# A change to a kernel

A Trainium2 kernel in raw Bass. Each change is traced through the code before it is run; then its result is given, and at the end why.

## The inputs

From the reference program:

~~~python
D_MODEL = 1024
BATCH = 1
SEQ = 512
DEPTH = 1
HEAD_DIM = 64
N_HEADS_TOTAL = D_MODEL // HEAD_DIM
A_HEADS = N_HEADS_TOTAL // 4
B_HEADS = 3 * N_HEADS_TOTAL // 8
C_HEADS = N_HEADS_TOTAL - A_HEADS - B_HEADS
C_KV_HEADS = 2
C_GROUP = C_HEADS // C_KV_HEADS
A_QK_DIM = HEAD_DIM // 2
A_V_DIM = HEAD_DIM
MOBA_BLOCK = 256
MOBA_TOPK = 3
MOBA_QCHUNK = 32
WINDOW = 128
DENSE_QBLOCK = 128
ALIBI_MAX = 8.0
A_Q_W = A_HEADS * 2 * A_QK_DIM
A_K_W = A_HEADS * 2 * A_QK_DIM
A_V_W = A_HEADS * A_V_DIM
B_W = B_HEADS * HEAD_DIM
C_Q_W = C_HEADS * HEAD_DIM
C_KV_W = C_KV_HEADS * HEAD_DIM
IN_WIDTH = A_Q_W + A_K_W + A_V_W + 3 * B_W + C_Q_W + 2 * C_KV_W
MIX_WIDTH = A_V_W + B_W + C_Q_W
PEER_HEADS = 8
PEER_NKEYS = 128
PEER_N = PEER_NKEYS * PEER_NKEYS
PEER_TOPK = 16
PEER_QDIM = 256
PEER_CHUNK = 128
N_MOD = 6
EPS = 1e-6
kernel_name = "hymba_diff_moba_swa_peer_adaln"
_drawn_inputs = setup_inputs
def setup_inputs(seed: int = 0) -> dict:
    key = jax.random.key(seed)
    ks = jax.random.split(key, 20)
    f32 = jnp.float32
    D = D_MODEL
    def nrm(k, shape, scale):
        return jax.random.normal(k, shape, f32) * scale
    return {
        "x": nrm(ks[0], (BATCH, SEQ, D), 1.0),
        "c": nrm(ks[1], (BATCH, D), 1.0),
        "norm1_g": 1.0 + nrm(ks[2], (DEPTH, D), 0.02),
        "norm2_g": 1.0 + nrm(ks[3], (DEPTH, D), 0.02),
        "w_ada": nrm(ks[4], (DEPTH, D, N_MOD * D), 0.5 * D ** -0.5),
        "b_ada": nrm(ks[5], (DEPTH, N_MOD * D), 0.02),
        "w_in": nrm(ks[6], (DEPTH, D, IN_WIDTH), D ** -0.5),
        "w_out": nrm(ks[7], (DEPTH, MIX_WIDTH, D), MIX_WIDTH ** -0.5),
        "lam_q1": nrm(ks[8], (DEPTH, A_QK_DIM), 0.1),
        "lam_k1": nrm(ks[9], (DEPTH, A_QK_DIM), 0.1),
        "lam_q2": nrm(ks[10], (DEPTH, A_QK_DIM), 0.1),
        "lam_k2": nrm(ks[11], (DEPTH, A_QK_DIM), 0.1),
        "subln_g": 1.0 + nrm(ks[12], (DEPTH, A_V_DIM), 0.02),
        "sinks": nrm(ks[13], (DEPTH, C_HEADS), 0.5),
        "peer_wq": nrm(ks[14], (DEPTH, D, PEER_HEADS * PEER_QDIM), D ** -0.5),
        "peer_keys": nrm(ks[15], (DEPTH, PEER_HEADS, 2, PEER_NKEYS, PEER_QDIM // 2), (PEER_QDIM // 2) ** -0.5),
        "peer_u": nrm(ks[16], (DEPTH, PEER_N, D), D ** -0.5),
        "peer_v": nrm(ks[17], (DEPTH, PEER_N, D), (PEER_HEADS * PEER_TOPK) ** -0.5),
        "final_g": 1.0 + nrm(ks[18], (D,), 0.02),
    }
def setup_inputs(seed=0):
    import zlib
    import numpy as np
    out = dict(_drawn_inputs(seed))
    spreads = {}
    factors = {'norm1_g': 8.0,
     'norm2_g': 8.0,
     'b_ada': 3.997,
     'lam_q1': 64.0,
     'lam_k1': 64.0,
     'lam_q2': 6.187,
     'lam_k2': 8.0,
     'subln_g': 8.0,
     'sinks': 64.0,
     'peer_wq': 3.691,
     'peer_keys': 3.719,
     'peer_u': 4.102,
     'peer_v': 3.717,
     'final_g': 8.142}
    for name, (base, spread) in spreads.items():
        noise = np.random.default_rng([zlib.crc32(name.encode()), seed]).standard_normal(out[name].shape)
        drawn = base * np.exp(spread * noise) if base else spread * noise
        out[name] = __import__('jax').numpy.asarray(drawn.astype(out[name].dtype))
    for name, factor in factors.items():
        out[name] = (out[name] * factor).astype(out[name].dtype)
    return out
~~~

## The kernel

This version passes the check below. Parts that the changes do not touch are left out, as marked.

~~~python
import numpy as np
import concourse.bass as bass
from concourse import mybir
from contextlib import ExitStack
P = 128
D, S = 1024, 512
KD = D // P
NT = S // P
HD = 64
NA, NB, NCH = 4, 6, 6
CG = NCH // 2
NHEADS = NA + NB + NCH
QK_TILES, V_COLS = 14, 768
IN_TILES = QK_TILES + V_COLS // P
PH, TOPK, NKEYS = 8, 16, 128
NCHUNK = NKEYS
GT = 1
DT = S - GT * P
GB = 32
AHEAD = 8
EPS = 1e-6
LAM_INIT = 0.8 - 0.6
MASKED = -1e30
SLOPES = [2.0 ** (-8.0 * n / NHEADS) for n in range(1, NHEADS + 1)]
def head_plan():
    plan = []
    for h in range(NA):
        maps = [(h // 2, 2 + h // 2, 64 * (h % 2) + 32 * m, 32) for m in range(2)]
        plan.append(("A", maps, 32 ** -0.5, SLOPES[NCH + h], h * HD, None))
    for h in range(NB):
        plan.append(("B", [(4 + h // 2, 7 + h // 2, 64 * (h % 2), 64)], 64 ** -0.5,
                     SLOPES[NCH + NA + h], 256 + h * HD, None))
    for h in range(NCH):
        kv = h // CG
        plan.append(("C", [(10 + h % CG, 13, 64 * kv, 64)], 64 ** -0.5, SLOPES[h], 640 + kv * HD, h))
    return plan
def peer_block_kernel(nc, x, c_col, norm1_col, w_ada, b_ada, w_in, w_out, lam_vecs, subln_row, sinks_row,
                      norm2_row, wq, keys_t, peer_u, peer_v, u_t, final_row, out):
    f32, u32, f32r = mybir.dt.float32, mybir.dt.uint32, mybir.dt.float32r
    ALU, ACT, AX = mybir.AluOpType, mybir.ActivationFunctionType, mybir.AxisListType.X
    ctx = ExitStack()
    with ctx:
        def sb(name, shape, dt=f32):
            return ctx.enter_context(nc.sbuf_tensor(name, shape, dt))
        def sem(name):
            return ctx.enter_context(nc.semaphore(name))
        base = -(-nc.sbuf_base // 32) * 32
        slab = sb("slab", [P, 184 * 256])
        def at(name, kib, shape, dt=f32):
            return nc.alloc_sbuf_tensor_at(name, shape, dt, offset=base + int(kib * 1024))
# ... lines 51 to 64 left out
        a_act = at("a_act", 20, [P, AHEAD, DT])
        y0 = at("y0", 32, [P, D])
        g_in = at("g_in", 36, [P, 2, DT // GB, 4, GB])
        cols = at("cols", 36, [P, 3, DT])
        v_raw = at("v_raw", 48, [P, 2, D])
# ... lines 70 to 76 left out
        g_out = [at("g_out0", 112, [P, P, GB]), at("g_out1", 140, [P, P, GB])]
        hot_j = at("hot_j", 128, [P, 2, 4, P])
        hot_i = at("hot_i", 132, [P, 2, 4, P])
# ... lines 80 to 102 left out
        MAPS = NA + NHEADS
# ... lines 104 to 118 left out
        iota16 = sb("iota16", [P, TOPK])
        iota_k = sb("iota_k", [P, NKEYS])
        stage = sb("stage", [P, 4], u32)
        four = sb("four", [P, 2, 4])
        dots = sb("dots", [P, 2])
        act_g = sb("act_g", [P, 2])
        wgt = sb("wgt", [P, 2])
        late = v_sb[:, :, :].rearrange("p t c -> p (t c)")
# ... lines 127 to 140 left out
        bank = {n: ctx.enter_context(nc.psum_tensor("bank_" + n, [P, 512], f32))
# ... lines 142 to 157 left out
        s_a1, s_hT, s_qk, s_v = sem("mod_cols_ready"), sem("hT_ready"), sem("qk_ready"), sem("v_ready")
# ... lines 159 to 166 left out
        s_stg, s_clear = sem("staged"), sem("slots_cleared")
        s_dot, s_dgelu, s_wgt, s_acc = sem("row_dots"), sem("row_gelus"), sem("row_weights"), sem("row_sums")
        s_hhi, s_hlo = sem("h_hi_ready"), sem("h_lo_ready")
        s_u, s_v = [sem("u_loaded0"), sem("u_loaded1")], [sem("v_loaded0"), sem("v_loaded1")]
        s_uhi, s_ulo, s_vhi, s_vlo = sem("u_hi_ready"), sem("u_lo_ready"), sem("v_hi_ready"), sem("v_lo_ready")
        s_a, s_gelu, s_pw, s_whi, s_w = sem("a_done"), sem("gelu_done"), sem("w_product"), sem("w_hi"), sem("w_ready")
        s_yv = sem("v_product_done")
        s_g = [sem("gates_loaded0"), sem("gates_loaded1")]
        s_four = sem("four_ready")
        s_j, s_i, s_gm, s_gt = sem("hot_j_ready"), sem("hot_i_ready"), sem("gates_made"), sem("gates_taken")
        s_gst = [sem("gates_stored0"), sem("gates_stored1")]
        s_x2, s_f2, s_fs, s_res = sem("x2_ready"), sem("x2_squares"), sem("x2_std"), sem("result_ready")
        gates = nc.dram_tensor("gates", [DT // GB, P, NCHUNK, GB], f32).ap()
        y_bank = [[bank["S0"], bank["S1"]], [bank["S2"], bank["T0"]], [bank["T1"], bank["G"]]]
        def after(eng, s, n):
            if isinstance(n, int) and n < 1:
                return
            eng.wait_ge(s, n)
        def within(i, last=NCHUNK - 1):
            return not isinstance(i, int) or i <= last
        def chunk_loop(eng, body, looped=(1, 14)):
            turns = NCHUNK // AHEAD
            for t in range(looped[0]):
                for c in range(AHEAD):
                    body(t * AHEAD + c, c)
            with eng.Fori(*looped) as t:
                for c in range(AHEAD):
                    body(t * AHEAD + c, c)
            for t in range(looped[1], turns):
                for c in range(AHEAD):
                    body(t * AHEAD + c, c)
        def over(i, c, n):
            return i // n if isinstance(i, int) else (i - c) // n + c // n
        def gate_blocks(eng, tile, body):
            if tile == 0:
                for b in range(4):
                    body(b, b % 2)
            else:
                with eng.Fori(2 * tile, 2 * tile + 2) as two:
                    for b in range(2):
                        body(2 * two + b, b)
        tally = {}
        def done(eng, ins, s):
            tally[s.name] = tally.get(s.name, 0) + 1
            ins.then_inc(s, 1)
            eng.wait_ge(s, tally[s.name])
        plan = head_plan()
        JOBS = [(i, j) for i in range(NT) for j in range(NHEADS)]
# ... lines 215 to 217 left out
        ADA_ORDER = [1, 0, 2, 4, 3, 5]
        ADA_HALVES = [(s, b) for s in ADA_ORDER for b in range(2)]
        N = len(JOBS)
        def key_tiles(i, j):
            return range(max(0, i - 1), i + 1) if plan[j][0] == "C" else range(i + 1)
        block = ctx.enter_context(nc.Block())
        @block.tensor
        def _(pe):
            def take(b, key):
                if fillings[b]:
                    pe.wait_ge(free[b], fillings[b])
                fillings[b] += 1
                turn[key] = (b, fillings[b])
                return bank[b]
            def emptied(key):
                b, n = turn[key]
                pe.wait_ge(free[b], n)
# ... lines 235 to 253 left out
            def mod_row(n):
                ps = take("G", ("row", n))
                pe.wait_ge(s_accd, n + 1)
                pe.matmul(ps[:, :], ones[:, :], mod_acc[:, n % 2, :], start=True, stop=False)
                pe.matmul(ps[:, :], ones[0:1, :], b_half[0:1, n % 2, :], start=False, stop=True)\
                    .then_inc(full["G"], 1)
# ... lines 260 to 286 left out
            def scores(J):
                i, j = JOBS[J]
                kt = key_tiles(i, j)
                for m, (qt, kk, part, rows) in enumerate(plan[j][1]):
                    b = f"S{maps_done[0] % 3}"
                    maps_done[0] += 1
                    ps = take(b, ("s", first_map[J] + m))
                    pe.matmul(ps[:, 0:len(kt) * P], qkT[part:part + rows, qt, i * P:i * P + P],
                              qkT[part:part + rows, kk, kt[0] * P:(kt[-1] + 1) * P],
                              start=True, stop=True).then_inc(full[b], 1)
            def transpose_probs(J):
                i, j = JOBS[J]
                b = f"T{J % 2}"
                ps = take(b, ("pT", J))
                if plan[j][0] == "A":
                    pe.wait_ge(s_comb, i * NA + j + 1)
                else:
                    pe.wait_ge(s_exp, first_map[J] + 1)
                for n, kt in enumerate(key_tiles(i, j)):
                    mm = pe.transpose(ps[:, n * P:n * P + P], Sb[:, first_map[J] % 4, n * P:n * P + P], ident[:, :])
                mm.then_inc(full[b], 1)
# ... lines 308 to 359 left out
            def key_scores(e):
                emptied(("q", e))
                for i in range(NT):
                    ps = take(kb[i], ("sc", e // 4, i)) if e % 4 == 0 else bank[kb[i]]
                    mm = pe.matmul(ps[:, (e % 4) * P:(e % 4) * P + P], qT[:, e % 3, i * P:i * P + P], keys[:, e, :],
                                   start=True, stop=True)
                    if e % 4 == 3:
                        mm.then_inc(full[kb[i]], 1)
                if e % 4 != 3:
                    mm.then_inc(s_qTu, 1)
# ... lines 370 to 381 left out
                if e >= 1:
                    key_scores(e - 1)
            key_scores(2 * PH - 1)
            def a_chunk(i, c):
                if not within(i):
                    return
                ps = bank[f"O{c % 2}"]
                after(pe, s_gelu, i - 1)
                pe.wait_ge(s_uhi, i + 1)
                pe.wait_ge(s_ulo, i + 1)
                q = c % 2
                for k in range(KD):
                    kk = slice(k * P, k * P + P)
                    pe.matmul(ps[:, 0:DT], u_hi[:, q, kk], h_hi[:, k, :], start=(k == 0), stop=False)
                    pe.matmul(ps[:, 0:DT], u_hi[:, q, kk], h_lo[:, k, :], start=False, stop=False)
                    mm = pe.matmul(ps[:, 0:DT], u_lo[:, q, kk], h_hi[:, k, :], start=False, stop=(k == KD - 1))
                mm.then_inc(s_a, 1)
            for i in range(NT):
                b, n = turn[("sc", 3, i)]
                pe.wait_ge(free[b], n)
            for k in range(KD):
                pe.wait_ge(s_hlo, k + 1)
                pe.wait_ge(s_hhi, k + 1)
            for i in range(AHEAD):
                a_chunk(i, i)
            for tile in range(NT - GT):
                ps = take("G", ("cols", tile))
                pe.wait_ge(s_idx, tile + 1)
                for n, m in enumerate((key_f[:, tile + GT, 0, :], key_f[:, tile + GT, 1, :], gate[:, tile + GT, :])):
                    mm = pe.transpose(ps[:, n * P:n * P + P], m, ident[:, :])
                mm.then_inc(full["G"], 1)
                def block_gates(tb, parity):
                    for b in range(GB // 4):
                        B = tb * (GB // 4) + b
                        ps = bank[f"T{b % 2}"]
                        after(pe, s_gt, B - 1)
                        pe.wait_ge(s_j, B + 1)
                        pe.wait_ge(s_i, B + 1)
                        for tok in range(4):
                            mm = pe.matmul(ps[:, tok * P:tok * P + P], hot_j[:, b % 2, tok, :], hot_i[:, b % 2, tok, :],
                                           start=True, stop=True)
                        mm.then_inc(s_gm, 1)
                gate_blocks(pe, tile, block_gates)
            emptied(("cols", NT - GT - 1))
            pe.wait_ge(s_gt, DT // 4)
            def v_chunk(i, c):
                pe.wait_ge(s_w, i + 1)
                pe.wait_ge(s_vlo, i + 1)
                q = c % 2
                first, last = isinstance(i, int) and i == 0, isinstance(i, int) and i == NCHUNK - 1
                for t in range(NT - GT):
                    tt = slice(t * P, t * P + P)
                    for n, (w, v) in enumerate(((w_hi, v_hi), (w_hi, v_lo), (w_lo, v_hi))):
                        for half in range(2):
                            mm = pe.matmul(y_bank[t][half][:, :], w[:, q, tt], v[:, q, half * 512:half * 512 + 512],
                                           start=(first and n == 0), stop=(last and n == 2))
                mm.then_inc(s_yv, 1)
            def both(i, c):
                v_chunk(i, c)
                a_chunk(i + AHEAD, c)
            chunk_loop(pe, both, (1, 15))
        def taken(eng, key):
            b, n = turn[key]
            eng.wait_ge(full[b], n)
            return bank[b]
        def emptied(eng, key):
            b, n = turn[key]
            eng.wait_ge(free[b], n)
        def half_used(eng, n):
            if n < 3:
                eng.wait_ge(s_modu, n + 1)
            else:
                taken(eng, "mod_cols" if n == 3 else ("row", n))
        def freeing(key):
            return free[turn[key][0]]
        def pv_done(eng, J):
            i, j = JOBS[J]
            if j % 8 == 7:
                taken(eng, ("o", i, j // 8))
            else:
                eng.wait_ge(s_pv, J + 1 - (J + 1) // 8)
        def map_bufs_free(eng, m):
            if m >= 4:
                J = max(a for a in range(N) if first_map[a] <= m - 4)
                taken(eng, ("pT", J))
        @block.sync
        def _(sp):
            def ada(n):
                s, b = ADA_HALVES[n]
                if n >= 2:
                    sp.wait_ge(s_accd, n - 1)
                    half_used(sp, n - 2)
                dst = ring_a[:, 4 * (n % 2):4 * (n % 2) + 4, :].rearrange("p a b -> p (a b)")
                at = s * D + b * 512
                sp.dma_start(dst.rearrange("p (k c) -> p k c", k=KD),
                             w_ada[:, at:at + 512].rearrange("(k p) c -> p k c", p=P)).then_inc(s_ada[n % 2], 16)
                sp.dma_start(b_half[0:1, n % 2, :], b_ada[0:1, at:at + 512]).then_inc(s_ada[n % 2], 16)
            def win(e):
                if e >= 8:
                    b, n = turn[("qk", e - 8)]
                    sp.wait_ge(full[b], n)
                sp.dma_start(ring_w[:, e % 8, :], w_in[e]).then_inc(s_win[e % 8], 16)
# ... lines 484 to 506 left out
            sp.dma_start(g1_row[:, :], final_row.partition_broadcast(P)).then_inc(s_fin, 16)
            def load_u(i, c):
                if within(i):
                    after(sp, s_ulo, i - 1)
                    sp.dma_start(u_raw[:, c % 2, :], u_t[bass.ds(i, 1)].rearrange("o p d -> p (o d)"))\
                      .then_inc(s_u[c % 2], 16)
            def load_v(i, c):
                if within(i):
                    after(sp, s_vlo, i - 1)
                    sp.dma_start(v_raw[:, c % 2, :], peer_v[bass.ds(i * P, P), :]).then_inc(s_v[c % 2], 16)
            def load_g(q, parity):
                if within(q, NCHUNK // 4 - 1):
                    after(sp, s_pw, 4 * (q - 1))
                    sp.dma_start(g_in[:, parity, :, :, :].rearrange("p b i t -> p b (i t)"),
                                 gates[:, :, bass.ds(4 * q, 4), :].rearrange("b p i t -> p b (i t)"))\
                      .then_inc(s_g[parity], 16)
            for e in (13, 14, 15):
                b, n = turn[("q", e)]
                sp.wait_ge(full[b], n)
            for i in range(AHEAD + 2):
                load_u(i, i)
            for tile in range(NT - GT):
                def store_gates(tb, parity):
                    sp.wait_ge(s_gt, (tb + 1) * (GB // 4))
                    sp.dma_start(gates[bass.ds(tb, 1)].rearrange("o p i t -> p (o i t)"),
                                 g_out[parity][:, :, :].rearrange("p i t -> p (i t)")).then_inc(s_gst[parity], 16)
                gate_blocks(sp, tile, store_gates)
            for parity in range(2):
                sp.wait_ge(s_gst[parity], 16 * (DT // GB // 2))
            sp.wait_ge(s_idx, NT)
            for q in range(2):
                load_g(q, q)
                load_v(q, q)
            def loads(i, c):
                load_v(i + 2, c)
                load_u(i + AHEAD + 2, c)
                if c % 4 == 3:
                    load_g(over(i, c, 4) + 2, c // 4)
            chunk_loop(sp, loads)
            for i in range(NT):
                sp.wait_ge(s_res, i + 1)
# ... lines 548 to 550 left out
        def _(pool):
# ... lines 552 to 567 left out
            for k in range(KD):
                emptied(pool, ("h2T", k))
                pool.wait_ge(s_hhi, k + 1)
                pool.tensor_tensor(h_lo[:, k, :], hT[:, k, GT * P:S], h_hi[:, k, :].bitcast(f32), ALU.subtract)\
                    .then_inc(s_hlo, 1)
            def split_u(i, c):
                if not within(i):
                    return
                pool.wait_ge(s_uhi, i + 1)
                pool.tensor_tensor(u_lo[:, c % 2, :], u_raw[:, c % 2, :], u_hi[:, c % 2, :].bitcast(f32),
                                   ALU.subtract).then_inc(s_ulo, 1)
            for i in range(AHEAD):
                split_u(i, i)
            for tile in range(NT - GT):
                emptied(pool, ("cols", tile))
                def hot_second(tb, parity):
                    for b in range(GB // 4):
                        B = tb * (GB // 4) + b
                        after(pool, s_gm, B - 1)
                        pool.sem_inc(s_clear, 1)
                        pool.tensor_copy(four[:, b % 2, :], cols[:, 1, bass.ds(tb * GB + 4 * b, 4)]).then_inc(s_four, 1)
                        pool.wait_ge(s_four, B + 1)
                        pool.sem_inc(s_clear, 1)
                        for tok in range(4):
                            ins = pool.tensor_scalar(hot_j[:, b % 2, tok, :], iota_k[:, :],
                                                     four[:, b % 2, tok:tok + 1], None, ALU.is_equal)
                        ins.then_inc(s_j, 1)
                gate_blocks(pool, tile, hot_second)
            def gather(n, c):
                if not within(n):
                    return
                if not isinstance(n, int) or n >= 4:
                    pool.wait_ge(s_dot, n - 3)
                    pool.sem_inc(s_clear, 1)
                    pool.wait_ge(s_acc, n - 3)
                    pool.sem_inc(s_clear, 1)
                pool.tensor_copy(stage[:, c % 4:c % 4 + 1], eidx[:, bass.ds(n, 1)]).then_inc(s_stg, 1)
                pool.wait_ge(s_stg, n + 1)
                pool.sem_inc(s_clear, 1)
                for table, slot in ((peer_u, 2 * (c % 4)), (peer_v, 2 * (c % 4) + 1)):
                    pool.indirect_dma_start(rows[slot][:, :], None, table[:, :],
                                            bass.IndirectOffsetOnAxis(stage[:, c % 4:c % 4 + 1], 0))\
                        .then_inc(s_got[slot], 16)
            pool.wait_ge(s_idx, NT)
            for parity in range(2):
                pool.wait_ge(s_gst[parity], 16 * (DT // GB // 2))
            gather(0, 0)
            gather(1, 1)
            def split_and_gather(i, c):
                split_u(i + AHEAD, c)
                gather(i + 2, c + 2)
            chunk_loop(pool, split_and_gather)
        @block.scalar
        def _(act):
# ... lines 622 to 657 left out
            def take_pT(J):
                n = len(key_tiles(*JOBS[J])) * P
                ps = taken(act, ("pT", J))
                if J >= 2:
                    pv_done(act, J - 2)
                act.activation(pT[:, J % 2, 0:n], ps[:, 0:n], ACT.Copy).then_inc(freeing(("pT", J)), 1)
# ... lines 664 to 688 left out
            def take_scores(g):
                for i in range(NT):
                    ps = taken(act, ("sc", g, i))
                    n = g * NT + i
                    if n >= 8:
                        act.wait_ge(s_scu, n - 7)
                    act.activation(sc[:, n % 8, :], ps[:, :], ACT.Copy).then_inc(freeing(("sc", g, i)), 1)
# ... lines 696 to 707 left out
            def u_high(i, c):
                if not within(i):
                    return
                after(act, s_a, i - 1)
                act.wait_ge(s_u[c % 2], 16 * (over(i, c, 2) + 1))
                act.activation(u_hi[:, c % 2, :], u_raw[:, c % 2, :], ACT.Copy).then_inc(s_uhi, 1)
            def v_high(i, c):
                if not within(i):
                    return
                after(act, s_yv, i - 1)
                act.wait_ge(s_v[c % 2], 16 * (over(i, c, 2) + 1))
                act.activation(v_hi[:, c % 2, :], v_raw[:, c % 2, :], ACT.Copy).then_inc(s_vhi, 1)
            def gelu(i, c):
                if not within(i):
                    return
                after(act, s_pw, i - AHEAD + 1)
                act.wait_ge(s_a, i + 1)
                act.activation(a_act[:, c % AHEAD, :], bank[f"O{c % 2}"][:, 0:DT], ACT.Gelu).then_inc(s_gelu, 1)
            u_high(0, 0)
            for i in range(AHEAD):
                u_high(i + 1, i + 1)
                gelu(i, i)
            for tile in range(NT - GT):
                act.wait_ge(s_gd, tile + 1)
                act.activation(gate[:, tile + GT, :], gate[:, tile + GT, :], ACT.Exp).then_inc(s_ge, 1)
                def take_gates(tb, parity):
                    for b in range(GB // 4):
                        B = tb * (GB // 4) + b
                        if b == 0:
                            after(act, s_gst[parity], 16 * over(tb, parity, 2))
                        act.wait_ge(s_gm, B + 1)
                        act.activation(g_out[parity][:, :, 4 * b:4 * b + 4].rearrange("p i t -> p t i"),
                                       bank[f"T{b % 2}"][:, :].rearrange("p (t i) -> p t i", t=4), ACT.Copy)\
                           .then_inc(s_gt, 1)
                gate_blocks(act, tile, take_gates)
            for tile in range(GT):
                act.wait_ge(s_gd, NT)
                act.activation(gate[:, tile, :], gate[:, tile, :], ACT.Exp).then_inc(s_ge, 1)
            for parity in range(2):
                act.wait_ge(s_gst[parity], 16 * (DT // GB // 2))
            v_high(0, 0)
            def parts(i, c):
                v_high(i + 1, c + 1)
                u_high(i + AHEAD + 1, c + 1)
                gelu(i + AHEAD, c)
                act.wait_ge(s_dot, i + 1)
                after(act, s_wgt, i - 1)
                act.activation(act_g[:, c % 2:c % 2 + 1], dots[:, c % 2:c % 2 + 1], ACT.Gelu).then_inc(s_dgelu, 1)
            chunk_loop(act, parts)
            act.wait_ge(s_f2, 1)
            act.activation(rstd[:, 2 * NT:3 * NT], ss[:, 2 * NT:3 * NT], ACT.Sqrt).then_inc(s_fs, 1)
        @block.vector
        def _(dve):
            def bcast(ap, shape):
                return ap.to_broadcast(shape)
# ... lines 763 to 796 left out
            def mod_row(n):
                ps = taken(dve, ("row", n))
                dst = {2: g1_row, 4: a2_row, 3: sh2_row, 5: g2_row}[ADA_HALVES[n][0]]
                at = slice(512 * ADA_HALVES[n][1], 512 * ADA_HALVES[n][1] + 512)
                if ADA_HALVES[n][0] == 4:
                    ins = dve.scalar_tensor_tensor(out=dst[:, at], in0=ps[:, :], scalar=1.0, in1=dst[:, at],
                                                   op0=ALU.add, op1=ALU.mult)
                else:
                    ins = dve.tensor_copy(dst[:, at], ps[:, :])
                ins.then_inc(freeing(("row", n)), 1)
# ... lines 807 to 884 left out
            def add_mixer(i):
                for half in range(2):
                    at = slice(512 * half, 512 * half + 512)
                    ps = taken(dve, ("y", i, half))
                    dve.tensor_tensor(mod_acc[:, half, :], ps[:, :], g1_row[:, at], ALU.mult)\
                       .then_inc(freeing(("y", i, half)), 1)
                    emptied(dve, ("y", i, half))
                    ins = dve.tensor_tensor(x_sb[:, i, at], x_sb[:, i, at], mod_acc[:, half, :], ALU.add)
                    done(dve, ins, s_x1 if half else s_dv)
# ... lines 894 to 961 left out
            HK = PH * TOPK
            def decode(i):
                pos = topp[:, i, :, :].rearrange("p h k -> p (h k)")
                done(dve, dve.tensor_scalar(side_u[:, 0, :], pos, 4, None, ALU.logical_shift_right), s_dv)
                done(dve, dve.tensor_scalar(side_u[:, 1, :], pos, 15, None, ALU.bitwise_and), s_dv)
                done(dve, dve.tensor_copy(side_f[:, :, :], side_u[:, :, :]), s_dv)
                done(dve, dve.tensor_copy(sif[:, :, :, :], si[:, i, :, :, :]), s_dv)
                for s in range(2):
                    hot = onehot.rearrange("p (a b) -> p a b", b=TOPK)
                    done(dve, dve.tensor_tensor(hot, iota16[:, :].unsqueeze(1).to_broadcast([P, HK, TOPK]),
                                                side_f[:, s, :].unsqueeze(2).to_broadcast([P, HK, TOPK]),
                                                ALU.is_equal), s_dv)
                    for h in range(PH):
                        hot = onehot.rearrange("p (h k a) -> p h k a", k=TOPK, a=TOPK)[:, h, :, :]
                        ins = dve.tensor_tensor(hot, hot, sif[:, h, s, :].unsqueeze(1).to_broadcast([P, TOPK, TOPK]),
                                                ALU.mult)
                        tally[s_dv.name] += 1
                        ins.then_inc(s_dv, 1)
                    dve.wait_ge(s_dv, tally[s_dv.name])
                    done(dve, dve.tensor_reduce(key_f[:, i, s, :], onehot.rearrange("p (a b) -> p a b", b=TOPK),
                                                AX, ALU.add), s_dv)
                if i < GT:
                    done(dve, dve.scalar_tensor_tensor(out=eidx[:, :], in0=key_f[:, i, 0, :], scalar=float(NKEYS),
                                                       in1=key_f[:, i, 1, :], op0=ALU.mult, op1=ALU.add), s_dv)
                gt = gate[:, i, :].rearrange("p (h k) -> p h k", k=TOPK)
                done(dve, dve.tensor_tensor(gt, topv[:, i, :, :], topv[:, i, :, 0:1].to_broadcast([P, PH, TOPK]),
                                            ALU.subtract), s_gd)
                dve.wait_ge(s_ge, tally[s_gd.name])
                done(dve, dve.tensor_reduce(gsum[:, :], gt, AX, ALU.add), s_dv)
                done(dve, dve.reciprocal(gsum[:, :], gsum[:, :]), s_dv)
                done(dve, dve.tensor_tensor(gt, gt, gsum[:, :].unsqueeze(2).to_broadcast([P, PH, TOPK]),
                                            ALU.mult), s_idx)
# ... lines 994 to 996 left out
            for tile in range(NT - GT):
                decode(tile + GT)
                ps = taken(dve, ("cols", tile))
                dve.tensor_copy(cols[:, :, tile * P:tile * P + P], ps[:, 0:3 * P].rearrange("p (a b) -> p a b", b=P))\
                   .then_inc(freeing(("cols", tile)), 1)
                emptied(dve, ("cols", tile))
                def hot_first(tb, parity):
                    for b in range(GB // 4):
                        B = tb * (GB // 4) + b
                        after(dve, s_gm, B - 1)
                        for tok in range(4):
                            n = tb * GB + 4 * b + tok
                            ins = dve.tensor_scalar(hot_i[:, b % 2, tok, :], iota_k[:, :], cols[:, 0, bass.ds(n, 1)],
                                                    cols[:, 2, bass.ds(n, 1)], ALU.is_equal, ALU.mult)
                        ins.then_inc(s_i, 1)
                gate_blocks(dve, tile, hot_first)
            for tile in range(GT):
                decode(tile)
            done(dve, dve.memset(y0[:, :], 0.0), s_dv)
            dve.wait_ge(s_gm, DT // 4)
            for parity in range(2):
                dve.wait_ge(s_gst[parity], 16 * (DT // GB // 2))
            def weigh(i, c):
                dve.wait_ge(s_g[(c // 4) % 2], 16 * (over(i, c, 8) + 1))
                dve.wait_ge(s_gelu, i + 1)
                dve.tensor_tensor(w_f[:, :].rearrange("p (b t) -> p b t", t=GB),
                                  a_act[:, c, :].rearrange("p (b t) -> p b t", t=GB),
                                  g_in[:, (c // 4) % 2, :, c % 4, :], ALU.mult).then_inc(s_pw, 1)
                dve.wait_ge(s_pw, i + 1)
                after(dve, s_yv, i - 1)
                dve.tensor_copy(w_hi[:, c % 2, :], w_f[:, :]).then_inc(s_whi, 1)
                dve.wait_ge(s_whi, i + 1)
                dve.tensor_tensor(w_lo[:, c % 2, :], w_f[:, :], w_hi[:, c % 2, :].bitcast(f32), ALU.subtract)\
                   .then_inc(s_w, 1)
                dve.wait_ge(s_w, i + 1)
            def row_sum(n, c):
                q = slice(c % 2, c % 2 + 1)
                dve.wait_ge(s_dgelu, n + 1)
                dve.tensor_tensor(wgt[:, q], act_g[:, q], gate[:, 0, bass.ds(n, 1)], ALU.mult).then_inc(s_wgt, 1)
                dve.wait_ge(s_wgt, n + 1)
                after(dve, s_acc, n)
                dve.wait_ge(s_got[2 * (c % 4) + 1], 16 * (over(n, c, 4) + 1))
                dve.scalar_tensor_tensor(out=y0[:, :], in0=rows[2 * (c % 4) + 1][:, :], scalar=wgt[:, q], in1=y0[:, :],
                                         op0=ALU.mult, op1=ALU.add).then_inc(s_acc, 1)
            def chunk(i, c):
                weigh(i, c)
                dve.wait_ge(s_vhi, i + 1)
                dve.tensor_tensor(v_lo[:, c % 2, :], v_raw[:, c % 2, :], v_hi[:, c % 2, :].bitcast(f32), ALU.subtract)\
                   .then_inc(s_vlo, 1)
                after(dve, s_dot, i)
                dve.wait_ge(s_got[2 * (c % 4)], 16 * (over(i, c, 4) + 1))
                dve.scalar_tensor_tensor(out=junk[:, :], in0=rows[2 * (c % 4)][:, :], scalar=1.0, in1=h2[:, 0, :],
                                         op0=ALU.mult, op1=ALU.mult, accum_out=dots[:, c % 2:c % 2 + 1])\
                   .then_inc(s_dot, 1)
                if not isinstance(i, int) or i:
                    row_sum(i - 1, c - 1 if c else AHEAD - 1)
# ... lines 1053 to 1076 left out
def kernel(**inputs):
# ... lines 1078 to 1098 left out
    for name, v in data.items():
        v = np.ascontiguousarray(v)
        arrays["in_" + name] = v
        args.append(nc.dram_tensor("in_" + name, v.shape, mybir.dt.from_np(v.dtype), kind="ExternalInput").ap())
    args.append(nc.dram_tensor("out_0", (1, S, D), mybir.dt.float32, kind="ExternalOutput").ap())
# ... lines 1104 to 1106 left out
~~~

## The check

Each version is built for the chip and then run in the instruction-level simulator with its race detector on. The run must end, and the outputs must be finite and agree with the reference within bounds. A version can fail by a data race, a semaphore race, a deadlock, NaN or inf, wrong values, a read of memory that it has not written, or a refusal by the build. The simulator fills memory that was never written with NaN and refuses most reads of bytes that still belong to an earlier tile. The race detector takes semaphore waits and drains, with what follows from them, as order. Queue order serves between TensorE's matmuls and transposes, except in the row-tile case below; on another engine it does not order a compute instruction's write after an earlier compute instruction's read, whatever the distance. It also counts as data races, when nothing orders them, two engines on one PSUM bank and 32-partition quadrant, reads included; two matmuls from different row tiles of one tiling mode into one bank and quadrant; and two Pool instructions in which different Q7 cores both read or both write the same 16 partitions, the cores being counted from each operand's start partition. A wait on an engine's compute instruction covers its earlier compute instructions. Most reads of SBUF or PSUM bytes last written under another tensor's name are refused, padding included.

## Change 1, to the kernel above

~~~diff
--- before.py
+++ after.py
@@ -18,6 +18,9 @@
 DT = S - GT * P
 GB = 32
 AHEAD = 8
+SPILL = 40
+EARLY = SPILL + AHEAD
+MAIN = NCHUNK - SPILL
 EPS = 1e-6
 LAM_INIT = 0.8 - 0.6
 MASKED = -1e30
@@ -119,7 +122,6 @@
         iota16 = sb("iota16", [P, TOPK])
         iota_k = sb("iota_k", [P, NKEYS])
         stage = sb("stage", [P, 4], u32)
-        four = sb("four", [P, 2, 4])
         dots = sb("dots", [P, 2])
         act_g = sb("act_g", [P, 2])
         wgt = sb("wgt", [P, 2])
@@ -172,11 +174,12 @@
         s_a, s_gelu, s_pw, s_whi, s_w = sem("a_done"), sem("gelu_done"), sem("w_product"), sem("w_hi"), sem("w_ready")
         s_yv = sem("v_product_done")
         s_g = [sem("gates_loaded0"), sem("gates_loaded1")]
-        s_four = sem("four_ready")
-        s_j, s_i, s_gm, s_gt = sem("hot_j_ready"), sem("hot_i_ready"), sem("gates_made"), sem("gates_taken")
+        s_j, s_gm, s_gt = sem("hot_rows_ready"), sem("gates_made"), sem("gates_taken")
+        s_as, s_al = sem("gelus_stored"), [sem("gelus_loaded0"), sem("gelus_loaded1")]
         s_gst = [sem("gates_stored0"), sem("gates_stored1")]
         s_x2, s_f2, s_fs, s_res = sem("x2_ready"), sem("x2_squares"), sem("x2_std"), sem("result_ready")
         gates = nc.dram_tensor("gates", [DT // GB, P, NCHUNK, GB], f32).ap()
+        spill = nc.dram_tensor("spill", [SPILL // 4, P, 4, DT], f32).ap()
         y_bank = [[bank["S0"], bank["S1"]], [bank["S2"], bank["T0"]], [bank["T1"], bank["G"]]]
         def after(eng, s, n):
             if isinstance(n, int) and n < 1:
@@ -184,27 +187,31 @@
             eng.wait_ge(s, n)
         def within(i, last=NCHUNK - 1):
             return not isinstance(i, int) or i <= last
-        def chunk_loop(eng, body, looped=(1, 14)):
-            turns = NCHUNK // AHEAD
-            for t in range(looped[0]):
-                for c in range(AHEAD):
-                    body(t * AHEAD + c, c)
-            with eng.Fori(*looped) as t:
-                for c in range(AHEAD):
-                    body(t * AHEAD + c, c)
-            for t in range(looped[1], turns):
-                for c in range(AHEAD):
-                    body(t * AHEAD + c, c)
+        def chunk_loop(eng, body, turns=((0, 1), (1, 9), (9, 10), (10, 11), (11, 15), (15, 16))):
+            for first, end in turns:
+                late = first * AHEAD >= MAIN
+                if end - first == 1:
+                    for c in range(AHEAD):
+                        body(first * AHEAD + c, c, late)
+                else:
+                    with eng.Fori(first, end) as t:
+                        for c in range(AHEAD):
+                            body(t * AHEAD + c, c, late)
+        def chunk_of(m, late):
+            if isinstance(m, int):
+                late = m >= MAIN
+            return m - MAIN if late else m + SPILL
         def over(i, c, n):
             return i // n if isinstance(i, int) else (i - c) // n + c // n
         def gate_blocks(eng, tile, body):
             if tile == 0:
                 for b in range(4):
-                    body(b, b % 2)
+                    body(b, b % 2, 16 + 2 * b)
             else:
                 with eng.Fori(2 * tile, 2 * tile + 2) as two:
                     for b in range(2):
-                        body(2 * two + b, b)
+                        body(2 * two + b, b, 4 * two + (16 + 4 * tile + 2 * b))
+        BEFORE = [range(0, 16), range(24, 28), range(36, 40)]
         tally = {}
         def done(eng, ins, s):
             tally[s.name] = tally.get(s.name, 0) + 1
@@ -382,45 +389,47 @@
                 if e >= 1:
                     key_scores(e - 1)
             key_scores(2 * PH - 1)
-            def a_chunk(i, c):
+            def a_chunk(i, c, part=range(KD)):
                 if not within(i):
                     return
                 ps = bank[f"O{c % 2}"]
-                after(pe, s_gelu, i - 1)
-                pe.wait_ge(s_uhi, i + 1)
-                pe.wait_ge(s_ulo, i + 1)
+                if part[0] == 0:
+                    after(pe, s_gelu, i - 1)
+                    pe.wait_ge(s_uhi, i + 1)
+                    pe.wait_ge(s_ulo, i + 1)
                 q = c % 2
-                for k in range(KD):
+                for k in part:
                     kk = slice(k * P, k * P + P)
                     pe.matmul(ps[:, 0:DT], u_hi[:, q, kk], h_hi[:, k, :], start=(k == 0), stop=False)
                     pe.matmul(ps[:, 0:DT], u_hi[:, q, kk], h_lo[:, k, :], start=False, stop=False)
                     mm = pe.matmul(ps[:, 0:DT], u_lo[:, q, kk], h_hi[:, k, :], start=False, stop=(k == KD - 1))
-                mm.then_inc(s_a, 1)
+                if part[-1] == KD - 1:
+                    mm.then_inc(s_a, 1)
             for i in range(NT):
                 b, n = turn[("sc", 3, i)]
                 pe.wait_ge(free[b], n)
             for k in range(KD):
                 pe.wait_ge(s_hlo, k + 1)
                 pe.wait_ge(s_hhi, k + 1)
-            for i in range(AHEAD):
-                a_chunk(i, i)
             for tile in range(NT - GT):
+                for i in BEFORE[tile]:
+                    a_chunk(i, i)
                 ps = take("G", ("cols", tile))
                 pe.wait_ge(s_idx, tile + 1)
                 for n, m in enumerate((key_f[:, tile + GT, 0, :], key_f[:, tile + GT, 1, :], gate[:, tile + GT, :])):
                     mm = pe.transpose(ps[:, n * P:n * P + P], m, ident[:, :])
                 mm.then_inc(full["G"], 1)
-                def block_gates(tb, parity):
+                def block_gates(tb, parity, i):
                     for b in range(GB // 4):
                         B = tb * (GB // 4) + b
                         ps = bank[f"T{b % 2}"]
                         after(pe, s_gt, B - 1)
                         pe.wait_ge(s_j, B + 1)
-                        pe.wait_ge(s_i, B + 1)
                         for tok in range(4):
                             mm = pe.matmul(ps[:, tok * P:tok * P + P], hot_j[:, b % 2, tok, :], hot_i[:, b % 2, tok, :],
                                            start=True, stop=True)
                         mm.then_inc(s_gm, 1)
+                        a_chunk(i + b // 4, 2 * parity + b // 4, range(2 * (b % 4), 2 * (b % 4) + 2))
                 gate_blocks(pe, tile, block_gates)
             emptied(("cols", NT - GT - 1))
             pe.wait_ge(s_gt, DT // 4)
@@ -436,10 +445,11 @@
                             mm = pe.matmul(y_bank[t][half][:, :], w[:, q, tt], v[:, q, half * 512:half * 512 + 512],
                                            start=(first and n == 0), stop=(last and n == 2))
                 mm.then_inc(s_yv, 1)
-            def both(i, c):
-                v_chunk(i, c)
-                a_chunk(i + AHEAD, c)
-            chunk_loop(pe, both, (1, 15))
+            def both(m, c, late):
+                v_chunk(m, c)
+                if not late and not (isinstance(m, int) and m + EARLY >= NCHUNK):
+                    a_chunk(m + EARLY, c)
+            chunk_loop(pe, both, ((0, 1), (1, 10), (10, 11), (11, 15), (15, 16)))
         def taken(eng, key):
             b, n = turn[key]
             eng.wait_ge(full[b], n)
@@ -510,38 +520,41 @@
                     after(sp, s_ulo, i - 1)
                     sp.dma_start(u_raw[:, c % 2, :], u_t[bass.ds(i, 1)].rearrange("o p d -> p (o d)"))\
                       .then_inc(s_u[c % 2], 16)
-            def load_v(i, c):
-                if within(i):
-                    after(sp, s_vlo, i - 1)
-                    sp.dma_start(v_raw[:, c % 2, :], peer_v[bass.ds(i * P, P), :]).then_inc(s_v[c % 2], 16)
-            def load_g(q, parity):
+            def load_v(m, c, late):
+                if within(m):
+                    after(sp, s_vlo, m - 1)
+                    sp.dma_start(v_raw[:, c % 2, :], peer_v[bass.ds(chunk_of(m, late) * P, P), :])\
+                      .then_inc(s_v[c % 2], 16)
+            def load_g(q, parity, late):
                 if within(q, NCHUNK // 4 - 1):
                     after(sp, s_pw, 4 * (q - 1))
                     sp.dma_start(g_in[:, parity, :, :, :].rearrange("p b i t -> p b (i t)"),
-                                 gates[:, :, bass.ds(4 * q, 4), :].rearrange("b p i t -> p b (i t)"))\
+                                 gates[:, :, bass.ds(chunk_of(4 * q, late), 4), :].rearrange("b p i t -> p b (i t)"))\
                       .then_inc(s_g[parity], 16)
+                    if late or (isinstance(q, int) and 4 * q >= MAIN):
+                        sp.dma_start(a_act[:, 4 * parity:4 * parity + 4, :].rearrange("p i t -> p (i t)"),
+                                     spill[bass.ds(q - MAIN // 4, 1)].rearrange("o p i t -> p (o i t)"))\
+                          .then_inc(s_al[parity], 16)
             for e in (13, 14, 15):
                 b, n = turn[("q", e)]
                 sp.wait_ge(full[b], n)
-            for i in range(AHEAD + 2):
-                load_u(i, i)
-            for tile in range(NT - GT):
-                def store_gates(tb, parity):
-                    sp.wait_ge(s_gt, (tb + 1) * (GB // 4))
-                    sp.dma_start(gates[bass.ds(tb, 1)].rearrange("o p i t -> p (o i t)"),
-                                 g_out[parity][:, :, :].rearrange("p i t -> p (i t)")).then_inc(s_gst[parity], 16)
-                gate_blocks(sp, tile, store_gates)
+            load_u(0, 0)
+            load_u(1, 1)
+            with sp.Fori(1, EARLY // 2 + 1) as two:
+                load_u(2 * two, 0)
+                load_u(2 * two + 1, 1)
             for parity in range(2):
                 sp.wait_ge(s_gst[parity], 16 * (DT // GB // 2))
             sp.wait_ge(s_idx, NT)
             for q in range(2):
-                load_g(q, q)
-                load_v(q, q)
-            def loads(i, c):
-                load_v(i + 2, c)
-                load_u(i + AHEAD + 2, c)
+                load_g(q, q, False)
+                load_v(q, q, False)
+            def loads(m, c, late):
+                load_v(m + 2, c, late)
+                if not late:
+                    load_u(m + EARLY + 2, c)
                 if c % 4 == 3:
-                    load_g(over(i, c, 4) + 2, c // 4)
+                    load_g(over(m, c, 4) + 2, c // 4, late)
             chunk_loop(sp, loads)
             for i in range(NT):
                 sp.wait_ge(s_res, i + 1)
@@ -576,23 +589,9 @@
                 pool.wait_ge(s_uhi, i + 1)
                 pool.tensor_tensor(u_lo[:, c % 2, :], u_raw[:, c % 2, :], u_hi[:, c % 2, :].bitcast(f32),
                                    ALU.subtract).then_inc(s_ulo, 1)
-            for i in range(AHEAD):
-                split_u(i, i)
-            for tile in range(NT - GT):
-                emptied(pool, ("cols", tile))
-                def hot_second(tb, parity):
-                    for b in range(GB // 4):
-                        B = tb * (GB // 4) + b
-                        after(pool, s_gm, B - 1)
-                        pool.sem_inc(s_clear, 1)
-                        pool.tensor_copy(four[:, b % 2, :], cols[:, 1, bass.ds(tb * GB + 4 * b, 4)]).then_inc(s_four, 1)
-                        pool.wait_ge(s_four, B + 1)
-                        pool.sem_inc(s_clear, 1)
-                        for tok in range(4):
-                            ins = pool.tensor_scalar(hot_j[:, b % 2, tok, :], iota_k[:, :],
-                                                     four[:, b % 2, tok:tok + 1], None, ALU.is_equal)
-                        ins.then_inc(s_j, 1)
-                gate_blocks(pool, tile, hot_second)
+            with pool.Fori(0, EARLY // 2) as two:
+                split_u(2 * two, 0)
+                split_u(2 * two + 1, 1)
             def gather(n, c):
                 if not within(n):
                     return
@@ -613,9 +612,10 @@
                 pool.wait_ge(s_gst[parity], 16 * (DT // GB // 2))
             gather(0, 0)
             gather(1, 1)
-            def split_and_gather(i, c):
-                split_u(i + AHEAD, c)
-                gather(i + 2, c + 2)
+            def split_and_gather(m, c, late):
+                if not late:
+                    split_u(m + EARLY, c)
+                gather(m + 2, c + 2)
             chunk_loop(pool, split_and_gather)
         @block.scalar
         def _(act):
@@ -717,20 +717,30 @@
                 after(act, s_yv, i - 1)
                 act.wait_ge(s_v[c % 2], 16 * (over(i, c, 2) + 1))
                 act.activation(v_hi[:, c % 2, :], v_raw[:, c % 2, :], ACT.Copy).then_inc(s_vhi, 1)
-            def gelu(i, c):
+            def gelu(i, slot, c, n4):
                 if not within(i):
                     return
-                after(act, s_pw, i - AHEAD + 1)
                 act.wait_ge(s_a, i + 1)
-                act.activation(a_act[:, c % AHEAD, :], bank[f"O{c % 2}"][:, 0:DT], ACT.Gelu).then_inc(s_gelu, 1)
+                act.activation(a_act[:, slot, :], bank[f"O{c % 2}"][:, 0:DT], ACT.Gelu).then_inc(s_gelu, 1)
+            def early(i, c, half, n4):
+                u_high(i + 1, c + 1)
+                gelu(i, bass.ds(4 * half + c, 1), c, n4)
+                if c == 3 and not (isinstance(i, int) and i >= SPILL):
+                    store(half, n4)
+            def store(half, n4):
+                after(act, s_as, 16 * n4)
+                act.wait_ge(s_gelu, 4 * n4 + 4)
+                act.dma_start(spill[bass.ds(n4, 1)].rearrange("o p i t -> p (o i t)"),
+                              a_act[:, bass.ds(4 * half, 4), :].rearrange("p i t -> p (i t)")).then_inc(s_as, 16)
             u_high(0, 0)
-            for i in range(AHEAD):
-                u_high(i + 1, i + 1)
-                gelu(i, i)
             for tile in range(NT - GT):
+                for i in BEFORE[tile]:
+                    early(i, i % 4, (i // 4) % 2, i // 4)
                 act.wait_ge(s_gd, tile + 1)
                 act.activation(gate[:, tile + GT, :], gate[:, tile + GT, :], ACT.Exp).then_inc(s_ge, 1)
-                def take_gates(tb, parity):
+                def take_gates(tb, parity, i):
+                    n4 = (i - 2 * parity) // 4
+                    half = n4 % 2 if isinstance(n4, int) else (n4 * -1 + 8 if tile == 1 else n4 + -10)
                     for b in range(GB // 4):
                         B = tb * (GB // 4) + b
                         if b == 0:
@@ -739,6 +749,17 @@
                         act.activation(g_out[parity][:, :, 4 * b:4 * b + 4].rearrange("p i t -> p t i"),
                                        bank[f"T{b % 2}"][:, :].rearrange("p (t i) -> p t i", t=4), ACT.Copy)\
                            .then_inc(s_gt, 1)
+                        if b % 4 == 3:
+                            c = 2 * parity + b // 4
+                            u_high(i + b // 4 + 1, c + 1)
+                            gelu(i + b // 4, bass.ds(4 * half + c, 1), c, n4)
+                            if c == 3 and tile < 2:
+                                store(half, n4)
+                    act.wait_ge(s_gt, (tb + 1) * (GB // 4))
+                    act.dma_start(gates[bass.ds(tb, 1)].rearrange("o p i t -> p (o i t)"),
+                                  g_out[parity][:, :, :].rearrange("p i t -> p (i t)")).then_inc(s_gst[parity], 16)
+                if tile == 2:
+                    act.wait_ge(s_as, 16 * (SPILL // 4))
                 gate_blocks(act, tile, take_gates)
             for tile in range(GT):
                 act.wait_ge(s_gd, NT)
@@ -746,12 +767,15 @@
             for parity in range(2):
                 act.wait_ge(s_gst[parity], 16 * (DT // GB // 2))
             v_high(0, 0)
-            def parts(i, c):
-                v_high(i + 1, c + 1)
-                u_high(i + AHEAD + 1, c + 1)
-                gelu(i + AHEAD, c)
-                act.wait_ge(s_dot, i + 1)
-                after(act, s_wgt, i - 1)
+            def parts(m, c, late):
+                v_high(m + 1, c + 1)
+                if not late:
+                    u_high(m + EARLY + 1, c + 1)
+                    if within(m + EARLY):
+                        act.wait_ge(s_pw, m + 1)
+                    gelu(m + EARLY, c, c, None)
+                act.wait_ge(s_dot, m + 1)
+                after(act, s_wgt, m - 1)
                 act.activation(act_g[:, c % 2:c % 2 + 1], dots[:, c % 2:c % 2 + 1], ACT.Gelu).then_inc(s_dgelu, 1)
             chunk_loop(act, parts)
             act.wait_ge(s_f2, 1)
@@ -1000,25 +1024,30 @@
                 dve.tensor_copy(cols[:, :, tile * P:tile * P + P], ps[:, 0:3 * P].rearrange("p (a b) -> p a b", b=P))\
                    .then_inc(freeing(("cols", tile)), 1)
                 emptied(dve, ("cols", tile))
-                def hot_first(tb, parity):
+                def hot_rows(tb, parity, i):
                     for b in range(GB // 4):
                         B = tb * (GB // 4) + b
                         after(dve, s_gm, B - 1)
                         for tok in range(4):
                             n = tb * GB + 4 * b + tok
-                            ins = dve.tensor_scalar(hot_i[:, b % 2, tok, :], iota_k[:, :], cols[:, 0, bass.ds(n, 1)],
-                                                    cols[:, 2, bass.ds(n, 1)], ALU.is_equal, ALU.mult)
-                        ins.then_inc(s_i, 1)
-                gate_blocks(dve, tile, hot_first)
+                            dve.tensor_scalar(hot_i[:, b % 2, tok, :], iota_k[:, :], cols[:, 0, bass.ds(n, 1)],
+                                              cols[:, 2, bass.ds(n, 1)], ALU.is_equal, ALU.mult)
+                            ins = dve.tensor_scalar(hot_j[:, b % 2, tok, :], iota_k[:, :], cols[:, 1, bass.ds(n, 1)],
+                                                    None, ALU.is_equal)
+                        ins.then_inc(s_j, 1)
+                gate_blocks(dve, tile, hot_rows)
             for tile in range(GT):
                 decode(tile)
             done(dve, dve.memset(y0[:, :], 0.0), s_dv)
             dve.wait_ge(s_gm, DT // 4)
             for parity in range(2):
                 dve.wait_ge(s_gst[parity], 16 * (DT // GB // 2))
-            def weigh(i, c):
+            def weigh(i, c, late):
                 dve.wait_ge(s_g[(c // 4) % 2], 16 * (over(i, c, 8) + 1))
-                dve.wait_ge(s_gelu, i + 1)
+                if late:
+                    dve.wait_ge(s_al[c // 4], 2 * (i - c) - 2 * MAIN + 16)
+                else:
+                    dve.wait_ge(s_gelu, i + SPILL + 1)
                 dve.tensor_tensor(w_f[:, :].rearrange("p (b t) -> p b t", t=GB),
                                   a_act[:, c, :].rearrange("p (b t) -> p b t", t=GB),
                                   g_in[:, (c // 4) % 2, :, c % 4, :], ALU.mult).then_inc(s_pw, 1)
@@ -1038,8 +1067,8 @@
                 dve.wait_ge(s_got[2 * (c % 4) + 1], 16 * (over(n, c, 4) + 1))
                 dve.scalar_tensor_tensor(out=y0[:, :], in0=rows[2 * (c % 4) + 1][:, :], scalar=wgt[:, q], in1=y0[:, :],
                                          op0=ALU.mult, op1=ALU.add).then_inc(s_acc, 1)
-            def chunk(i, c):
-                weigh(i, c)
+            def chunk(i, c, late):
+                weigh(i, c, late)
                 dve.wait_ge(s_vhi, i + 1)
                 dve.tensor_tensor(v_lo[:, c % 2, :], v_raw[:, c % 2, :], v_hi[:, c % 2, :].bitcast(f32), ALU.subtract)\
                    .then_inc(s_vlo, 1)
~~~

### Trace

**Step 1. Hunks in order.**
- Constants: SPILL=40, EARLY=48, MAIN=88. `four`, `s_four` and `s_i` go; `s_as`, `s_al[2]` and DRAM `spill` [10,128,4,384] arrive.
- `chunk_loop` runs turns 0, 1–8, 9, 10, 11–14, 15 with a `late` flag; `chunk_of` rotates the chunk order; `gate_blocks` passes a chunk number.
- PE: `a_chunk` can run in parts; 48 chunks run before the main loop, some inside gate blocks (banks O0/O1 among T0/T1).
- SP: rotated `load_v` and `load_g`, a reload of `a_act` from `spill`, looped `load_u`; gate stores leave.
- Pool: looped `split_u`; `hot_second` leaves.
- ACT: `early`, `store`, gelus in the gate blocks, gate stores on its own queue.
- DVE: both one-hots in `hot_rows`; `weigh` waits on `s_al` or `s_gelu`.

**Step 2. Are chunks 0..47 each done once?**
BEFORE[0] gives 0..15. Tile 0 passes 16,18,20,22, two chunks each: 16..23. BEFORE[1] gives 24..27. Tile 1, two=2: 8+20=28 and 30; two=3: 32 and 34, ending at 35. BEFORE[2] gives 36..39. Tile 2, two=4: 16+24=40 and 42; two=5: 44 and 46, ending at 47. Each engine uses the same numbers, so the count is EARLY.

**Step 3. `a_act` slots and the spill.**
`n4 = (i - 2 * parity) // 4` gives 4,4,5,5 in tile 0, two+5 = 7,8 in tile 1, two+6 = 10,11 in tile 2. Half is `n4 * -1 + 8` = 1,0 and `n4 + -10` = 0,1: always n4%2. Chunk 40 therefore lands in slot 0, as `weigh(0)` reads it.
Can a gelu overwrite a half still being stored? Gelus of group n4 follow `store(n4-1)`, whose `after(act, s_as, 16 * n4)` with that argument requires stores 0..n4-2 complete. For group 10, `act.wait_ge(s_as, 16 * (SPILL // 4))` requires 160, all ten stores. The store reads its slots after `act.wait_ge(s_gelu, 4 * n4 + 4)`, so the ACT-to-DMA order is explicit. Each `s_as` store waits for the one before it, so no two DMAs fill one count together.

**Step 4. u ring.**
`u_high(i)` overwrites slot i%2 after `s_a` ≥ i-1, so chunk i-2 is finished; PE had waited for `s_ulo` there, which covers Pool's read too. Pool writes `u_lo` after `s_uhi` ≥ i+1, which follows the same `s_a`. SP loads 0,1 and then 2..49 through `Fori(1, 25)`, each after `s_ulo` ≥ i-1. Pool splits 0..47, ACT prepares 0..48. The main loop continues at 50, 48 and 49 respectively. Inside tile 1, `u_high(29, 1)` waits for 16·(28//2+0+1)=240 on `s_u[1]`; loads 1,3..29 are 15, so 240 is right.

**Step 5. PE parts interleaved with gates.**
The first part (b%4=0) waits for `s_gelu` ≥ i-1, hence O{c%2} was read for chunk i-2. The later parts accumulate with start false; the gate matmuls between them start in T0/T1. The Trainium skill states that `first_mm` clears only the output's own bank, so the open O group keeps its bits. T reuse is held by `after(pe, s_gt, B - 1)`. `s_a` increments only when `part[-1] == KD - 1`.

**Step 6. Does the gate phase lock up?**
At b=3 PE does gate B and the last part of chunk i; ACT copies B, then does `u_high(i+1)` (needs `s_a` ≥ i, the previous chunk) and `gelu(i)` (needs chunk i, already issued). PE at b=4 needs `u_hi` and `u_lo` of i+1; ACT has issued the former, and Pool's loop depends on nothing else. PE's gate b=5 needs `s_gt` up to b=3, earlier on ACT. Before each tile both PE and ACT run BEFORE first; DVE's `decode` waits meanwhile for `s_ge`, which PE's a_chunks do not need. No cycle.

**Step 7. Gate stores on ACT.**
`act.wait_ge(s_gt, (tb + 1) * (GB // 4))` precedes each DMA; the next use of that `g_out` waits for 16·(tb//2) on its parity. Six stores per parity give 96, the count SP, Pool, DVE and ACT all await before overlapping uses.

**Step 8. One-hots on DVE, waits lost on Pool.**
`hot_i` and `hot_j` slot b%2 are rewritten after `s_gm` ≥ B-1, so block B-2 was consumed. The one `s_j` increment sits on the last instruction, and a wait on it covers the earlier ones. `cols` is read after `emptied(dve, ("cols", tile))`. The removed Pool waits protected `four` and `hot_j` only; the gather still waits for `s_idx` and `s_gst`. Does `load_g`, overlapping `cols` at 36 KiB, follow DVE's reads? `s_gst` ← `s_gt` ← `s_gm` ← `s_j`: yes. The operands are fp32 SBUF with [P,1] scalars, legal on DVE.

**Step 9. Main loop limits.**
Looped turns 1–8: m ≤ 71, so u loads reach 121; turns 9 and 10 are integers, where `within` cuts. PE loops to turn 9: 79+48=127; turn 10 skips. Turns 11–14: m+2 ≤ 121 gives chunk 33; q ≤ 31 gives spill row 9. At m=86, `chunk_of(88)` is 0 in the integer turn. Turn 10, c=3: q=20+2=22, 88 ≥ MAIN, spill row 0.

**Step 10. Reload against old slots.**
q=22 waits for `s_pw` ≥ 84, so m=80..83 have been read from both `g_in[0]` and slots 0..3; gelus of 120..123 were consumed by them. Spill rows were complete at ACT's 160 wait, before gelu 40, whose `s_gelu` DVE observed before `s_pw`. `weigh` at turn 11 needs 16·11−176+16=16, at turn 15 80: five loads per half. DMA order to DVE closes.

**Step 11. Main loop cycle?**
ACT parts(m) waits for chunk m+48, which follows PE `v_chunk(m)`; that needs `s_w` (gelu m+40, eight turns back) and `s_vlo` from `v_high(m)` in parts(m-1). `gelu(m+48)` overwrites slot c after `s_pw` ≥ m+1. `row_sum(m-1)` needs `s_dgelu` from parts(m-1). All point backwards.

**Step 12. New operand shape.**
`a_act[:, bass.ds(4 * half + c, 1), :]` keeps a size-1 dimension, [128,1,384], against bank [128,384]. Element counts agree; the Trainium skill does not say whether the builder insists on equal rank. This stays a small risk.

**Step 13. Values.**
Gates, v rows and activations all follow m+40 up to m=87 and m-88 afterwards; only summation order changes. `start` and `stop` remain at m=0 and m=127.

**Step 14. Weighing.**
Nothing traced reaches a fault. The riskiest new access is the reload of `a_act` from `spill`; `after(sp, s_pw, 4 * (q - 1))` together with ACT's 160 wait closes it. The remaining doubt is step 12 and the symbolic expressions. A pass is the forecast.

Verdict before the run: it passes the check (chance of passing: 82 in 100).

### Result

The version passed the check.

## Why change 1 passed

A near version failed with a semaphore race:

~~~text
SemaphoreRace: Activation (I-6581) waits for semaphore $219 gelus_stored >= 16, which can be met by Activation (I-6554) (incremented it to 16) and also by Activation (I-6576) (incremented it to 32): on hardware the wait may pass after either.
~~~

From that version to this one:

~~~diff
--- before.py
+++ after.py
@@ -725,10 +725,9 @@
             def early(i, c, half, n4):
                 u_high(i + 1, c + 1)
-                if c == 0:
-                    after(act, s_as, 16 * (n4 - 1))
                 gelu(i, bass.ds(4 * half + c, 1), c, n4)
                 if c == 3 and not (isinstance(i, int) and i >= SPILL):
                     store(half, n4)
             def store(half, n4):
+                after(act, s_as, 16 * n4)
                 act.wait_ge(s_gelu, 4 * n4 + 4)
                 act.dma_start(spill[bass.ds(n4, 1)].rearrange("o p i t -> p (o i t)"),
@@ -754,6 +753,4 @@
                             c = 2 * parity + b // 4
                             u_high(i + b // 4 + 1, c + 1)
-                            if c == 0:
-                                after(act, s_as, 16 * (n4 - 1))
                             gelu(i + b // 4, bass.ds(4 * half + c, 1), c, n4)
                             if c == 3 and tile < 2:
@@ -762,4 +759,6 @@
                     act.dma_start(gates[bass.ds(tb, 1)].rearrange("o p i t -> p (o i t)"),
                                   g_out[parity][:, :, :].rearrange("p i t -> p (i t)")).then_inc(s_gst[parity], 16)
+                if tile == 2:
+                    act.wait_ge(s_as, 16 * (SPILL // 4))
                 gate_blocks(act, tile, take_gates)
             for tile in range(GT):
@@ -1047,5 +1046,5 @@
                 dve.wait_ge(s_g[(c // 4) % 2], 16 * (over(i, c, 8) + 1))
                 if late:
-                    dve.wait_ge(s_al[c // 4], 16 * (over(i, c, 8) - MAIN // 8 + 1))
+                    dve.wait_ge(s_al[c // 4], 2 * (i - c) - 2 * MAIN + 16)
                 else:
                     dve.wait_ge(s_gelu, i + SPILL + 1)
~~~

The easiest break is the new semaphore `gelus_stored`: all ten ACT stores into `spill` raise it by 16. In `store`, `after(act, s_as, 16 * n4)` makes ACT see every earlier store complete before it issues the next, so one DMA at most is in flight on that semaphore. Each value waited for then has one possible source.

The near version had no wait on `s_as` in `store`; it waited on it before the first gelu of a group, `after(act, s_as, 16 * (n4 - 1))`. Group 2 waits for 16 there after stores 0 and 1 have both been issued. The message says the same: `gelus_stored >= 16` can be met by I-6554 or by I-6576, likely those two stores. The rule comes from the message, and the Trainium skill's DMA page supports it: with two DMAs in flight on one semaphore, a wait can pass before the earlier has fully landed. ACT could then overwrite `a_act` slots still being read (not run).

With the gelu waits gone, a half is still safe. Group n4 follows `store(n4-1)`, which waited for stores 0..n4-2. Group 11 has no such store before it, since `tile < 2` skips the one for group 10; `act.wait_ge(s_as, 16 * (SPILL // 4))`, 160, covers it and completes the rows for the reload.

On a chip. No chip run of this version is shown, and a pass in the simulator leaves that open.

The trace in hindsight. The forecast was right. Step 3 decided it: it saw that each store waits for the one before, "so no two DMAs fill one count together", which is exactly what the near version lacked. Step 10 rests rightly on the 160 wait.

Step 11 is false in "gelu m+40, eight turns back": `gelu(m + EARLY, c, c, None)` puts gelu m+40 in parts(m-8), eight chunks or one turn back, and before the loop for m below 8. The dependence still points backwards.

Two smaller slips change nothing. Step 3's "Gelus of group n4 follow `store(n4-1)`" does not hold for group 11, which has no `store(10)` before it; the 160 wait covers that group too. Step 8's "protected `four` and `hot_j` only" leaves out `emptied(pool, ("cols", tile))`, which ordered Pool's read of `cols` after DVE's write; that read went with the wait.

The pass settles step 12's doubt about the `bass.ds(4 * half + c, 1)` operand and step 14's about the symbolic expressions, for the build and the simulator.

To carry over. When a change adds a run of DMAs that all raise one semaphore, check for each intermediate wait that every later DMA on that semaphore is issued after the wait, or after the DMAs that the wait counts have completed; a wait placed before the next issue keeps one in flight.
